# A change to a kernel

A Trainium2 kernel in raw Bass. Each change is traced through the code before it is run; then its result is given, and at the end why.

## The inputs

From the reference program:

~~~python
D_MODEL = 1024
BATCH = 1
SEQ = 256
DEPTH = 1
CONV_DIM = 1024
CONV_WIDTH = 3
DIFF_HEADS = 8
DIFF_HEAD_DIM = 64
DIFF_V_DIM = 2 * DIFF_HEAD_DIM
Q_BLOCK = 128
N_BUCKETS = 32
MAX_DISTANCE = 128
MEM_LEN = 256
CROSS_HEADS = 4
CROSS_HEAD_DIM = D_MODEL // CROSS_HEADS
PEER_HEADS = 8
N_KEYS = 128
N_EXPERTS = N_KEYS * N_KEYS
PEER_TOPK = 16
PEER_DK = 256
PEER_DK_HALF = PEER_DK // 2
PEER_CHUNK = 128
IN_SPLITS = [CONV_DIM, CONV_DIM, CONV_DIM,
             DIFF_HEADS * 2 * DIFF_HEAD_DIM,
             DIFF_HEADS * 2 * DIFF_HEAD_DIM,
             DIFF_HEADS * DIFF_V_DIM,
             D_MODEL, D_MODEL]
IN_COLS = sum(IN_SPLITS)
DEPTH_2 = 2
N_A = DEPTH_2 // 2
N_B = DEPTH_2 - N_A
HEAD_DIM = 64
MIX_WIDTH = D_MODEL
MEM_HEADS = 4
MEM_WIDTH = MEM_HEADS * HEAD_DIM
MAIN_WIDTH = MIX_WIDTH - MEM_WIDTH
POOL_WINDOWS = (2, 4, 8, 16)
POOL_GROUPS = len(POOL_WINDOWS)
POOL_GROUP_DIM = MAIN_WIDTH // POOL_GROUPS
SWA_Q_HEADS = MAIN_WIDTH // HEAD_DIM
WINDOW = 128
def setup_inputs(seed=0):
    out = dict(first_inputs(seed))
    for name, value in second_inputs(seed + 1).items():
        if name != "x":
            out[name + "_2"] = value
    return out
def setup_inputs(seed=0):
    import zlib
    import numpy as np
    out = dict(_drawn_inputs(seed))
    spreads = {}
    factors = {'lambda_q1': 5.273,
     'lambda_k2': 8.0,
     'subln_g': 6.29,
     'norm_cross_g': 8.0,
     'norm_mem_g': 8.0,
     'norm_ffn_g': 8.0,
     'w_pq': 3.941,
     'sub_keys': 3.964,
     'peer_u': 4.354,
     'peer_v': 3.938,
     'norm_mix_2': 4.254,
     'pool_scale_2': 4.228,
     'kv_norm_2': 8.0,
     'k_norm_2': 8.0,
     'q_norm_2': 23.104,
     'mem_norm_2': 8.0,
     'mem_q_norm_2': 8.0,
     'mem_k_norm_2': 8.0,
     'sinks_2': 64.0,
     'norm_mlp_2': 5.459}
    for name, (base, spread) in spreads.items():
        noise = np.random.default_rng([zlib.crc32(name.encode()), seed]).standard_normal(out[name].shape)
        drawn = base * np.exp(spread * noise) if base else spread * noise
        out[name] = __import__('jax').numpy.asarray(drawn.astype(out[name].dtype))
    for name, factor in factors.items():
        out[name] = (out[name] * factor).astype(out[name].dtype)
    return out
~~~

## The kernel

This version passes the check below. Parts that the changes do not touch are left out, as marked.

~~~python
import math
from contextlib import ExitStack
import numpy as np
import concourse.bass as bass
from concourse import mybir
F32 = mybir.dt.float32
F32R = mybir.dt.float32r
I32 = mybir.dt.int32
U32 = mybir.dt.uint32
ALU = mybir.AluOpType
ACT = mybir.ActivationFunctionType
AX = mybir.AxisListType
P = 128
D = 1024
S = 256
KC = D // P
TB = S // P
CW = 512
HEADS = 8
HD = 64
CROSS_HEADS = 4
BUCKETS = 32
MAX_DISTANCE = 128
PH = 8
TOPK = 16
NKEYS = 128
PAIRS = PH * TOPK
# ... lines 28 to 31 left out
POOL_GROUP = SWA_HEADS * HD // len(POOL_WINDOWS)
# ... lines 33 to 35 left out
HW = CW // 2
BIAS_ROW = 3 * P
RAW = 3
HI = 3
# ... lines 40 to 46 stand in the diff
TURN_FIRST = ("cross", "memb")
VEC = {}
for _name, _n in [("mix", 8), ("cross", 8), ("mem", 8), ("ffn", 8), ("mixa", 8), ("mixb", 8), ("mlpa", 8),
                  ("mlpb", 8), ("kv", 8), ("mem2a", 8), ("mem2b", 8), ("conv", 24), ("subln", 1),
# ... lines 51 to 54 left out
CHUNKS = (["q", "q", "k", "k", "v", "v", "cx", "cx", "cc", "cc", "cb", "cb", "gc", "gc", "ga", "ga"]
# ... lines 56 to 62 left out
MEMORY = ("mkva", "mkvb")
PAIRED = ("q", "k", "cx", "ck", "cq", "upa", "upb")
FIRST_CHUNK = {"mix": CHUNKS.index("q"), "mem": CHUNKS.index("ck"), "cross": CHUNKS.index("cq"),
               "ffn": CHUNKS.index("pq"), "mem2": CHUNKS.index("mkva"), "mixa": CHUNKS.index("ina"),
               "mlpa": CHUNKS.index("upa"), "mixb": CHUNKS.index("kvb"), "mlpb": CHUNKS.index("upb")}
# ... lines 68 to 81 stand in the diff
        turn.append(uses[s])
        before.append(held[s])
        uses[s] += 1
        held[s] = n
    return slot, turn, before
SLOT, TURN, BEFORE = ring()
# ... lines 88 to 91 left out
def plan():
    lin, last, misc, early = {}, {}, {}, {}
    lin_uses, misc_uses = [0] * 4, [0] * 4
    def place(where, uses, key, bank=None):
        bank = len(where) % 4 if bank is None else bank
        where[key] = 4 * uses[bank] + bank
        uses[bank] += 1
    half = wide = 0
# ... lines 100 to 133 left out
    def m(*name):
        place(misc, misc_uses, name, len(misc) % 2 if name[0] == "sc" else None)
# ... lines 136 to 142 left out
        for key in between:
# ... lines 144 to 163 left out
    attention("diff", HEADS, 2, 1)
    m("subm")
    for j in range(4):
        m("sub", j)
# ... lines 168 to 176 stand in the diff
    for i, l in enumerate("ab"):
        place(misc, misc_uses, ("mkr", l), i)
    norm("mixa")
    m("mqr", "a")
# ... lines 181 to 191 left out
def build(nc, x_in, mem_in, mem2_in, wstream, experts, vecs_in, bc_in, final_g, rel_in, keys_in, pool_in,
          consts_in, onehot_in, cnt_in, scratch, out):
    LIN, LAST, MISC, EARLY = plan()
    ctx = ExitStack()
    with ctx:
# ... lines 197 to 199 left out
        def sem(name):
            sems[name] = ctx.enter_context(nc.semaphore(name))
            return sems[name]
        raw = sb("raw", [P, RAW, KC, HW])
        w_hi = sb("w_hi", [P, HI, KC, HW], F32R)
        w_lo = sb("w_lo", [P, LO, KC, HW], F32R)
# ... lines 206 to 208 left out
        op_hi, op_lo = op[:, 0], op[:, 1]
# ... lines 210 to 220 left out
        def part(at, *shape):
            n = int(np.prod(shape))
            v = arena[:, at:at + n]
            if len(shape) == 2:
                v = v.rearrange("p (a b) -> p a b", a=shape[0])
            if len(shape) == 3:
                v = v.rearrange("p (a b c) -> p a b c", a=shape[0], b=shape[1])
            if len(shape) == 4:
                v = v.rearrange("p (a b c d) -> p a b c d", a=shape[0], b=shape[1], c=shape[2])
            return v
# ... lines 231 to 246 left out
        k_cross = part(2048, KC, S)
        v_cross = part(4096, TB, D)
        q_cross = part(6144, KC, S)
        sq = part(14336, KC, S)
        junk = part(16384, KC, S)
# ... lines 252 to 261 stand in the diff
        pool_w = part(6656, 2 * len(POOL_BLOCKS), P)
        mq_half = part(8448, 2, 2, S)
        sq2 = part(11520, KC, S)
        raw2 = part(13568, KC, S)
        q_swa = part(0, 2, KC, S)
# ... lines 267 to 296 left out
        mem_hi = op_hi[:, 0], op_hi[:, 1]
        mem_lo = op_lo[:, 1], op_lo[:, 0]
        mem_sq, mem_root = spare[:, 0:4, :], spare[:, 4:8, :]
        memory_banks = 4, 5
        diag = xn[:, 0, :].rearrange("p (s n) -> p s n", s=GSLOTS)
        expert = xn[:, 1, 0:256].rearrange("p (t n) -> p t n", t=TB).bitcast(I32)
        weight = xn[:, 1, 256:512].rearrange("p (t n) -> p t n", t=TB)
# ... lines 304 to 312 left out
        bank_pairs = [ctx.enter_context(nc.psum_tensor(f"banks{i}", [P, 2, 512], F32)) for i in range(4)]
        banks = [bank_pairs[i // 2][:, i % 2, :] for i in range(8)]
        raw_in = [sem(f"raw_in{i}") for i in range(RAW)]
        hi_ready = sem("hi_ready")
        lo_ready = sem("lo_ready")
# ... lines 318 to 323 left out
        half_done = sem("half_done")
# ... lines 325 to 332 left out
        ident_in = sem("ident_in")
        vecs_in_s = sem("vecs_in_s")
        bc_in_s = sem("bc_in_s")
        row_in = sem("row_in")
# ... lines 337 to 343 stand in the diff
        slope_diags = sem("slope_diags")
        late_windows = sem("late_windows")
        memory_roots = sem("memory_roots")
        swa_out = sem("swa_out")
# ... lines 348 to 372 left out
        experts_ready = sem("experts_ready")
        gathered = [sem(f"gathered{i}") for i in range(GSLOTS)]
# ... lines 375 to 384 left out
        row_free = sem("row_free")
        acc_used = sem("acc_used")
        count = {}
        def chain(eng, ins, s):
            count[id(s)] = count.get(id(s), 0) + 1
            ins.then_inc(s, 1)
            eng.wait_ge(s, count[id(s)])
# ... lines 392 to 394 left out
        def lin_bank(key):
            return banks[LIN[key] % 4]
        def misc_bank(key):
            return banks[4 + MISC[key] % 4]
        def wait_lin(eng, key):
            if key in EARLY:
                eng.wait_ge(first_block_done, EARLY[key])
            else:
                eng.wait_ge(half_done, LAST[key])
        def wait_misc(eng, key):
            eng.wait_ge(misc_full, MISC_ORDER[key] + 1)
        def empty_lin(ins, key):
            ins.then_inc(lin_free[LIN[key] % 4], 1)
        def empty_misc(ins, key):
            ins.then_inc(misc_free[MISC[key] % 4], 1)
        def lin_emptied(eng, key):
            eng.wait_ge(lin_free[LIN[key] % 4], LIN[key] // 4 + 1)
        def misc_emptied(eng, key):
            eng.wait_ge(misc_free[MISC[key] % 4], MISC[key] // 4 + 1)
# ... lines 414 to 444 left out
        def point(eng, name):
            eng.wait_ge(ready, POINTS.index(name) + 1)
# ... lines 447 to 451 left out
        def window_parts(t):
            first, last = t * P // POOL_GROUP, (t * P + P - 1) // POOL_GROUP
# ... lines 454 to 456 left out
        def _(sp):
            def load(n):
                r, landed = raw[:, SLOT[n], :, :], raw_in[SLOT[n]]
                if CHUNKS[n // 2] in WIDE:
                    at = n % 2 * 4 * HW
# ... lines 462 to 465 left out
                sp.dma_start(r, wstream[STREAM[n]].rearrange("p (a b) -> p a b", a=KC)).then_inc(landed, 16)
            for tb in range(TB):
                sp.dma_start(x[:, tb, :], x_in[tb * P:(tb + 1) * P, :]).then_inc(x_in_s[tb], 16)
            load(0)
# ... lines 470 to 477 stand in the diff
                if n == 2 * CHUNKS.index("ina"):
                    point(sp, "kmem_b")
                if n == 2 * CHUNKS.index("ina") + 1:
                    sp.wait_ge(gathered[GSLOTS - 1], 16 * (TB * PAIRS // GSLOTS))
                load(n)
            for j in range(4):
                lin_emptied(sp, ("downb", j))
                tb, c = j % 2, slice(j // 2 * CW, (j // 2 + 1) * CW)
                sp.dma_start(out[tb * P:(tb + 1) * P, c], x[:, tb, c]).then_inc(out_s, 16)
            sp.wait_ge(out_s, 64)
        @block.gpsimd
        def _(pool):
            pool.memset(small[:, 14:16], -0.5).then_inc(pool_chain, 1)
            pool.wait_ge(pool_chain, 1)
            def rstd(n, tb=None):
                _, _, ms, rs = stats(n)
                c = slice(0, TB) if tb is None else slice(tb, tb + 1)
                at = roots_before(n if tb is None else (n, tb))
                pool.wait_ge(mean_sq, at + 1)
# ... lines 497 to 499 left out
            for k in range(TB * PAIRS):
                if k % TOPK == 0:
                    pool.wait_ge(experts_ready, k // TOPK + 1)
# ... lines 503 to 506 left out
                pool.wait_ge(row_free, k + 1)
                at = k % PAIRS
                pool.indirect_dma_start(
                    rows[:, k % GSLOTS, :], None, experts,
                    bass.IndirectOffsetOnAxis(ap=expert[:, k // PAIRS, at:at + 1], axis=0))\
                    .then_inc(gathered[k % GSLOTS], 16)
            rstd("final", 1)
            rstd("mixa", 1)
            done = [1]
            def step(ins):
                done[0] += 1
                ins.then_inc(pool_chain, 1)
                pool.wait_ge(pool_chain, done[0])
            pool.wait_ge(pool_in_s, 32)
            w0, w1 = win[:, 0], win[:, 1]
            for t in (3, 4):
# ... lines 523 to 529 left out
                for lo, hi, group in window_parts(t):
                    ins = pool.tensor_tensor(w0[lo:hi, t, :], sums[group + 1][lo:hi, t, :], cnt[lo:hi, t, :], ALU.mult)
# ... lines 532 to 549 left out
        def _(act):
            act.dma_start(consts[:, :], consts_in[:, 0:3 * P + TOPK]).then_inc(ident_in, 16)
# ... lines 552 to 555 left out
            halves = [0]
            def high_parts(upto):
                for n in range(halves[0], min(upto, NHALF)):
                    act.wait_ge(raw_in[SLOT[n]], 16 * (TURN[n] + 1))
                    if n >= HI:
                        act.wait_ge(half_done, n - HI + 1)
                    act.activation(w_hi[:, n % HI, :, :], raw[:, SLOT[n], :, :], ACT.Copy).then_inc(hi_ready, 1)
                halves[0] = max(halves[0], upto)
# ... lines 564 to 573 left out
            def high_rows(n, gain_, buf, k=0, tiles=range(4)):
                for j in tiles:
# ... lines 576 to 578 left out
                    for f in range(2):
                        t = 2 * j + f
                        e = act.activation(op_hi[:, buf, t, :], misc_bank(("xT", n, j))[:, f * S:(f + 1) * S], ACT.Copy,
                                           scale=gain(gain_)[:, t:t + 1])
                    e.then_inc(norm_hi, 1)
            def squares_and_rows(n, weight, buf):
# ... lines 585 to 589 left out
                for c in range(2):
                    high_parts(LAST[(weight, 2 * c)] + 2)
                    square(c, 0)
                    if c == 0:
# ... lines 594 to 600 stand in the diff
            def sum_squares_of_sum(n, weight):
                for c in range(2):
                    high_parts(LAST[(weight, 2 * c)] + 2)
                    for tb in range(TB):
                        lin_emptied(act, (weight, 2 * c + tb))
                        at = slice(c * CW, (c + 1) * CW)
# ... lines 607 to 609 left out
            def exps(kind, u):
# ... lines 611 to 620 left out
                for qb in range(TB):
                    n = seen_keys(kind, qb)
                    scale = {}
                    if kind == "cross":
                        scale = dict(scale=roots_of("cross")[:, qb:qb + 1])
                    if kind in ("mema", "swa", "memb"):
                        scale = dict(scale=query_inv.rearrange("p a b -> p (a b)")[:, query_at(kind, u, qb)])
# ... lines 628 to 633 left out
            def turned(kind, i):
# ... lines 635 to 637 left out
                elif i >= 2:
                    wait_misc(act, ("O", kind, i - 2))
# ... lines 640 to 669 left out
            def copy_lin(key, dst, scale=None):
                product(key)
                src = lin_bank(key)
                if len(dst.shape) == 3:
                    src = src.rearrange("p (a b) -> p a b", a=2)
                e = act.activation(dst, src, ACT.Copy, scale=scale) if scale is not None \
                    else act.activation(dst, src, ACT.Copy)
                empty_lin(e, key)
# ... lines 678 to 749 left out
            sum_squares("mem2", xn)
            for j in range(4):
                copy_lin(("cv", j), v_cross[:, j % 2, j // 2 * CW:(j // 2 + 1) * CW])
            squares_and_rows("cross", "mixo", 1)
            for j in range(4):
# ... lines 755 to 784 stand in the diff
                act.activation(gact[:, s:s + 2], dots[:, s:s + 2], ACT.Gelu,
                               scale=stats("ffn")[3][:, k // PAIRS:k // PAIRS + 1]).then_inc(gelu_ready, 1)
                act.wait_ge(gelu_ready, k // 2 + 2)
                act.wait_ge(row_free, k + 2)
                for e in range(2):
                    at = k % PAIRS + e
                    act.activation(wact[:, s + e:s + e + 1], gact[:, s + e:s + e + 1], ACT.Copy,
                                   scale=weight[:, k // PAIRS, at:at + 1]).then_inc(wact_ready, 1)
# ... lines 793 to 798 left out
            def high_block(tb, j):
                for f in range(2):
                    t = 2 * j + f
                    e = act.activation(op_hi[:, 0, t, tb * P:(tb + 1) * P],
                                       misc_bank(("xT", "mixa", j))[:, f * S + tb * P:f * S + (tb + 1) * P], ACT.Copy,
                                       scale=gain("mixa")[:, t:t + 1])
                return e
            def memory_high(l, j):
                key = ("xT", "mem2" + "ab"[l], j)
                wait_misc(act, key)
                if l == 1 and j == 0:
                    act.wait_ge(hf_ready, 2)
                for f in range(2):
                    t = 2 * j + f
                    e = act.activation(mem_hi[l][:, t, :], misc_bank(key)[:, f * S:(f + 1) * S], ACT.Copy,
                                       scale=gain("mem2" + "ab"[l])[:, t:t + 1])
                e.then_inc(norm_hi, 1)
            def take_memory(l, c):
                act.wait_ge(half_done, LAST[("mkv" + "ab"[l], c)])
# ... lines 818 to 823 left out
            def root_memory(l):
                key = ("mkr", "ab"[l])
                wait_misc(act, key)
                empty_misc(act.activation(mem_root[:, 2 * l:2 * l + 2, :],
# ... lines 828 to 858 stand in the diff
                        top_exps((n + AHEAD) // PH, (n + AHEAD) % PH)
                    weigh_rows(n * TOPK + j)
                    memory_work(n * TOPK + j)
                    if n == TB * PH - 1 and j == 10:
# ... lines 863 to 897 left out
            def pool_high(g, j):
                t = 3 * g + j
                wait_misc(act, ("pool", g, j))
                act.activation(op_hi[:, 1, t, :], misc_bank(("pool", g, j))[:, 0:S], ACT.Copy,
                               scale=gain("pool")[:, t:t + 1]).then_inc(pool_hi, 1)
            def take_queries(key, t, dst, gain_):
# ... lines 904 to 906 left out
                for c in range(2):
                    lo, hi = c * HD, (c + 1) * HD
# ... lines 909 to 949 left out
            def memory_means():
                key = ("qr", 3)
                wait_misc(act, key)
                empty_misc(act.activation(query_root[:, 3, :], misc_bank(key)[:, 0:8], ACT.Identity,
                                          bias=small[:, 9:10]), key)
# ... lines 955 to 966 left out
        def _(pe):
            state = {"half": 0, "misc": 0}
            def fill_misc(key):
                assert MISC_ORDER[key] == state["misc"], key
                state["misc"] += 1
                j = MISC[key]
                if j >= 4:
                    pe.wait_ge(misc_free[j % 4], j // 4)
                return misc_bank(key)
            def lin_bank_free(key):
                j = LIN[key]
                if j >= 4:
                    pe.wait_ge(lin_free[j % 4], j // 4)
            def half_chunk(by_feature, src, hi_made=None, lo_made=None, first=True, last=True, between=None,
                           amid=None):
                n = state["half"]
                state["half"] += 1
                name = CHUNKS[n // 2]
                i = CHUNKS[:n // 2].count(name)
                key = (name, 2 * (i % 2 if name.startswith("down") else i) + n % 2)
                if first:
                    lin_bank_free(key)
                hi, lo = w_hi[:, n % HI, :, :], w_lo[:, n % LO, :, :]
                pe.wait_ge(hi_ready, n + 1)
                for ks in (range(4), range(4, KC)) if amid else (range(KC),):
                    if amid and ks[0]:
                        amid()
                    for r in range(2):
                        if r and between:
                            between()
                        for turn, (w, a) in enumerate(((hi, op_hi), (lo, op_hi), (hi, op_lo))):
                            if r == 0 and turn == 1:
                                pe.wait_ge(lo_ready, n + 1)
                            for kc in ks:
                                if r == 0 and turn == 0 and hi_made:
                                    hi_made(kc)
                                if r == 0 and turn == 2 and lo_made:
                                    lo_made(kc)
                                part_, tokens_ = slice(r * P, (r + 1) * P), slice(r * HW, (r + 1) * HW)
                                start = turn == 0 and kc == 0 and first and (r == 0 or last and not amid)
                                stop = turn == 2 and kc == KC - 1 and last
                                l, m = (w[:, kc, part_], a[:, src, kc, :]) if by_feature \
                                    else (a[:, src, kc, part_], w[:, kc, :])
                                mm = pe.matmul(lin_bank(key)[:, tokens_], l, m, start=start, stop=stop,
                                               skip_group_check=bool(amid) or not (first and last))
                mm.then_inc(half_done, 1)
# ... lines 1013 to 1128 left out
            def normed(n, k=0):
                def made(s):
                    return lambda kc: kc % 2 or pe.wait_ge(s, norm_pairs(n, k) + kc // 2 + 1)
                return dict(hi_made=made(norm_hi), lo_made=made(norm_lo))
# ... lines 1133 to 1246 left out
            last_turns = product_and_norm(0, "mixo", "cross", hi_made=merged_made(merged_hi),
                                          lo_made=merged_made(merged_lo))
# ... lines 1249 to 1253 left out
            for t in range(KC):
                lin_emptied(pe, ("ck", t))
                lin_emptied(pe, ("cq", t))
            attention("cross", CROSS_HEADS, 1, 2,
                      lambda h, qb: [(q_cross[:, 2 * h + e, qb * P:(qb + 1) * P], k_cross[:, 2 * h + e, :])
                                     for e in range(2)],
# ... lines 1260 to 1271 stand in the diff
                        mm = pe.matmul(token_rows[tb][:, kc // 4, kc % 4 * P:(kc % 4 + 1) * P],
                                       half[:, 1, kc, tb * P:(tb + 1) * P].bitcast(F32), ident,
# ... lines 1274 to 1299 stand in the diff
                    for f in range(2):
                        at = (2 * j + f) * P
                        mm = pe.matmul(misc_bank(("xT", "mixa", j))[:, f * S + tb * P:f * S + (tb + 1) * P],
                                       src[:, at:at + P], root_diag[:, tb, :], start=True, stop=True,
                                       skip_group_check=True)
                    mms.append(mm)
                return mms
            def memory_turns(l):
                for j in range(4):
                    b = fill_misc(("xT", "mem2" + "ab"[l], j))
# ... lines 1310 to 1317 stand in the diff
                            at = (2 * j + f) * P
                            mm = pe.matmul(b[:, f * S + tb * P:f * S + (tb + 1) * P], mem_rows[:, tb, at:at + P],
                                           mem_diag[:, tb, :], start=True, stop=True, skip_group_check=True)
                        if tb == TB - 1:
# ... lines 1322 to 1352 stand in the diff
                pe.wait_ge(memory_taken, 3 + l)
                pe.matmul(b, mean64, mem_sq[:, 2 * l:2 * l + 2, :], start=True, stop=True).then_inc(misc_full, 1)
# ... lines 1355 to 1375 stand in the diff
                    s = k % GSLOTS
                    at = k % PAIRS
                    pe.wait_ge(diag_ready, k + 1)
                    for n in range(2):
# ... lines 1380 to 1386 stand in the diff
                        for j in range(4):
                            fill_misc(("xT", "mixa", j))
                        pe.wait_ge(root_ready, TB * ROOTED.index("mixa") + 1)
                        turn_block(0, x[:, 0, :])[-1].then_inc(early_turned, 1)
            def mlp(l, last_turns, next_norm=None):
                paired_half(0, amid=last_turns, **normed("mlp" + l))
# ... lines 1393 to 1403 left out
            pe.wait_ge(root_ready, TB * ROOTED.index("mixa") + 2)
# ... lines 1405 to 1407 left out
            def query_means(key, t0):
                b = fill_misc(key)
                for tb in range(TB):
                    for f in range(2):
                        at = 4 * tb + 2 * f
# ... lines 1413 to 1486 left out
        def _(dve):
# ... lines 1488 to 1492 left out
            def signalled():
                dve.wait_ge(dve_chain, count[id(dve_chain)])
            halves = [0]
            def low_parts(upto):
                for n in range(halves[0], min(upto, NHALF)):
                    dve.wait_ge(hi_ready, n + 1)
                    if n >= LO:
                        dve.wait_ge(half_done, n - LO + 1)
                    dve.tensor_tensor(w_lo[:, n % LO, :, :], raw[:, SLOT[n], :, :],
                                      w_hi[:, n % HI, :, :].bitcast(F32), ALU.subtract).then_inc(lo_ready, 1)
                halves[0] = max(halves[0], upto)
# ... lines 1504 to 1523 left out
            def low_row(n, gain_, buf, j, k=0, last=True):
                dve.wait_ge(norm_hi, norm_pairs(n, k) + j + 1)
                for f in range(2):
                    t = 2 * j + f
                    ins = dve.scalar_tensor_tensor(op_lo[:, buf, t, :], misc_bank(("xT", n, j))[:, f * S:(f + 1) * S],
# ... lines 1529 to 1550 left out
            def add_piece(weight, j, times=None):
# ... lines 1552 to 1555 left out
                if times is None:
                    ins = dve.tensor_tensor(xs, lin_bank(key), xs, ALU.add)
                else:
                    ins = dve.scalar_tensor_tensor(xs, lin_bank(key), times[:, tb:tb + 1], xs, ALU.mult, ALU.add)
# ... lines 1560 to 1575 left out
            def maxima(kind, u, bias_ap=None, sink=None):
# ... lines 1577 to 1581 left out
                if bias_ap is not None:
                    for qb in range(TB):
                        n = seen_keys(kind, qb)
                        ins = dve.tensor_tensor(prob[:, r, qb, 0:n], b[:, qb, 0:n], bias_ap[:, S - n:S], ALU.add)
# ... lines 1586 to 1596 left out
                    ins = dve.tensor_tensor(nmax[:, r, :], nmax[:, r, :], stats("cross")[3], ALU.mult)
# ... lines 1598 to 1707 left out
            for j in range(2):
                at = 2 * j * HD
                do(dve.tensor_tensor(bc[:, at:at + HD], bc[:, at:at + HD], bc[:, at + HD:at + 2 * HD], ALU.mult))
                dve.tensor_reduce(small[:, j:j + 1], bc[:, at:at + HD], AX.X, ALU.add).then_inc(lam_sums, 1)
# ... lines 1712 to 1773 left out
            dve.wait_ge(half_done, LAST[("ga", 3)])
# ... lines 1775 to 1787 left out
            for j in range(4):
# ... lines 1789 to 1795 left out
                hi, lo = op_hi[:, 0, 2 * j:2 * j + 2, :], op_lo[:, 0, 2 * j:2 * j + 2, :]
                dve.tensor_copy(hi, g).then_inc(merged_hi, 1)
                dve.wait_ge(merged_hi, j + 1)
                dve.tensor_tensor(lo, g, hi.bitcast(F32), ALU.subtract).then_inc(merged_lo, 1)
            rs = add_and_take("mixo", "cross", "cross", 1)
            do(dve.tensor_scalar(rs, rs, (D // CROSS_HEADS) ** -0.5, None, ALU.mult))
            sum_tiles("cq", range(3), q_cross)
            sum_tiles("cq", (3,), q_cross, 1)
            low_parts(LAST[("cq", 7)] + 2)
            attention("cross", CROSS_HEADS, 1, 2, lambda u: {},
# ... lines 1806 to 1819 stand in the diff
                at = slice(h * TOPK, (h + 1) * TOPK)
                step(dve.tensor_copy(half_score, score[:, tb, 2 * h:2 * h + 2, :]))
                for r in range(2):
                    k0 = 8 * r
# ... lines 1824 to 1853 left out
                dve.scalar_tensor_tensor(expert[:, tb, at], found[:, 0, :], float(NKEYS), found[:, 1, :],
                                         ALU.mult, ALU.add).then_inc(experts_ready, 1)
                dve.wait_ge(top_exp, turn + 1)
# ... lines 1857 to 1859 left out
            def mean_of_block(n, tb, at):
                _, ss, ms, _ = stats(n)
                dve.wait_ge(squares, squares_of("ffn") + at)
                dve.tensor_scalar(ms[:, tb:tb + 1], ss[:, tb:tb + 1], 1.0 / D, 1e-6, ALU.mult, ALU.add)\
                   .then_inc(mean_sq, 1)
            def dot_row(k):
                s = k % GSLOTS
                if k % 2 == 0:
                    dve.wait_ge(gelu_ready, max(k - GSLOTS, -2) // 2 + 2)
                dve.wait_ge(gathered[s], (k // GSLOTS + 1) * 16)
# ... lines 1870 to 1872 left out
            def add_rows(tb):
                dve.wait_ge(row_free, GSLOTS + (tb + 1) * PAIRS)
# ... lines 1875 to 1877 left out
            def memory_low(l, j):
                key = ("xT", "mem2" + "ab"[l], j)
                dve.wait_ge(norm_hi, norm_pairs("mem2", l) + j + 1)
                if j == 0:
                    dve.wait_ge(hf_ready, 2) if l == 0 else dve.wait_ge(half_done, LAST[("mkva", 1)])
                for f in range(2):
                    t = 2 * j + f
                    ins = dve.scalar_tensor_tensor(mem_lo[l][:, t, :], misc_bank(key)[:, f * S:(f + 1) * S],
                                                   gain("mem2" + "ab"[l])[:, t:t + 1], mem_hi[l][:, t, :].bitcast(F32),
                                                   ALU.mult, ALU.subtract)
                ins.then_inc(norm_lo, 1)
                dve.wait_ge(norm_lo, norm_pairs("mem2", l) + j + 1)
                dve.sem_inc(misc_free[MISC[key] % 4], 1)
            def norm_memory(l):
                misc_emptied(dve, ("mkr", "ab"[l]))
                r = mem_root[:, 2 * l:2 * l + 2, :]
                do(dve.reciprocal(r, r))
# ... lines 1895 to 1917 stand in the diff
                    if left:
                        k = left.pop(0)
                        dot_row(k)
                        memory_work(k)
# ... lines 1922 to 1935 stand in the diff
                    mean_of_block("final", 0, 1)
                if n == PH + 3:
                    dve.wait_ge(gfin_in, 16)
                    dve.wait_ge(rstd_s, roots_before(("final", 0)) + 1)
# ... lines 1940 to 1947 left out
            def low_block(tb, j):
                for f in range(2):
                    t, c = 2 * j + f, slice(tb * P, (tb + 1) * P)
                    ins = dve.scalar_tensor_tensor(op_lo[:, 0, t, c],
# ... lines 1952 to 1967 left out
            dve.wait_ge(squares, squares_of("ffn") + 4)
# ... lines 1969 to 1975 left out
            for j in range(4):
# ... lines 1977 to 1979 left out
                dve.sem_inc(misc_free[MISC["xT", "mixa", j] % 4], 1)
# ... lines 1981 to 1990 left out
            def windows(t, point_=None):
# ... lines 1992 to 1997 left out
                ins = dve.tensor_tensor(w0[:, t, :], w0[:, t, :], u_pool[:, t, :], ALU.subtract)
# ... lines 1999 to 2037 left out
            def mlp(l):
# ... lines 2039 to 2041 left out
                for g in range(4):
                    if g < 2:
                        sum_tiles("up" + l, range(6) if g == 0 else range(6, 16), hidden)
                    dve.wait_ge(hidden_ready, 16 * "ab".index(l) + 4 * (g + 1))
# ... lines 2046 to 2145 left out
    keys = i["sub_keys"][0].transpose(3, 1, 0, 2).reshape(P, -1)
# ... lines 2147 to 2163 left out
~~~

## The check

Each version is built for the chip and then run in the instruction-level simulator with its race detector on. The run must end, and the outputs must be finite and agree with the reference within bounds. A version can fail by a data race, a semaphore race, a deadlock, NaN or inf, wrong values, a read of memory that it has not written, or a refusal by the build. The simulator fills memory that was never written with NaN and refuses most reads of bytes that still belong to an earlier tile. The race detector takes semaphore waits and drains, with what follows from them, as order. Queue order serves between TensorE's matmuls and transposes, except in the row-tile case below; on another engine it does not order a compute instruction's write after an earlier compute instruction's read, whatever the distance. It also counts as data races, when nothing orders them, two engines on one PSUM bank and 32-partition quadrant, reads included; two matmuls from different row tiles of one tiling mode into one bank and quadrant; and two Pool instructions in which different Q7 cores both read or both write the same 16 partitions, the cores being counted from each operand's start partition. A wait on an engine's compute instruction covers its earlier compute instructions. Most reads of SBUF or PSUM bytes last written under another tensor's name are refused, padding included.

## Change 1, to the kernel above

~~~diff
--- before.py
+++ after.py
@@ -40,7 +40,6 @@
 LO = 2
 GSLOTS = 8
 AHEAD = 2
-EARLY_SLOTS = 5
 EXP_AT = 12
 SWA_ORDER = [h for j in range(SWA_TILES) for h in (6 * (j // 3) + j % 3, 6 * (j // 3) + 3 + j % 3)]
 POOL_BLOCKS = [(0, 0), (1, 0), (0, 1), (1, 1), (2, 1), (1, 2), (2, 2)]
@@ -68,14 +67,14 @@
 STREAM = list(range(NHALF))
 _at = 2 * CHUNKS.index("ina")
 STREAM[_at:_at + 4] = [_at + 3, _at, _at + 1, _at + 2]
-SPARE = 2 * CHUNKS.index("mkva") % RAW
+SPARE = 2 * CHUNKS.index("pq") % RAW
 def ring():
-    first, later = 2 * CHUNKS.index("mkva"), 2 * CHUNKS.index("ina")
+    first, later = 2 * CHUNKS.index("pq"), 2 * CHUNKS.index("ina")
     slot, turn, before = [], [], []
     uses, held = [0] * RAW, [None] * RAW
     for n in range(NHALF):
         if n == first:
-            uses[SPARE] += 1
+            uses[SPARE] += 2
             held[SPARE] = None
         s = n % RAW if n < first else (SPARE + 1 + (n - first) % 2) % RAW if n < later else (SPARE + n - later) % RAW
         slot.append(s)
@@ -168,9 +167,8 @@
     norm("cross")
     attention("cross", CROSS_HEADS, 1, 2)
     norm("ffn")
-    for tb in range(TB):
-        for j in range(4):
-            m("sc", tb, j)
+    for h in range(PH):
+        m("sc", h)
     for l in "ab":
         for j in range(4):
             place(misc, misc_uses, ("xT", "mem2" + l, j), j % 2)
@@ -252,10 +250,10 @@
         sub_mean = part(6144, S)[0:HEADS, :]
         sub_root = part(6400, S)[0:HEADS, :]
         sub_step = part(6656, S)[0:HEADS, :]
-        q_peer = part(12288, 2 * PH, S)
-        keys = part(10240, 2 * PH, NKEYS)
+        keys = raw[:, SPARE, :, :].rearrange("p a (b k) -> p (a b) k", b=2)
         rows = part(0, GSLOTS, 2 * D)
         score = part(16384, TB, 2 * PH, NKEYS)
+        staged = [part(at, 2, S) for at in 2 * [19456, 19968] + 2 * [16384, 16896]]
         u_pool = part(0, SWA_TILES, S)
         win = part(2048, 2, SWA_TILES, S)
         cnt = part(5120, SWA_TILES, S)
@@ -337,7 +335,7 @@
         bias_out = sem("bias_out")
         bias_spread = sem("bias_spread")
         bias_in = sem("bias_in")
-        keys_in_s = sem("keys_in_s")
+        scores_ready = sem("scores_ready")
         gfin_in = sem("gfin_in")
         pool_in_s = sem("pool_in_s")
         alibi_in = sem("alibi_in")
@@ -470,8 +468,11 @@
             sp.wait_ge(ident_in, 16)
             sp.wait_ge(vecs_in_s, 16)
             for n in range(1, NHALF):
-                if n == 2 * CHUNKS.index("mkva"):
+                if n == 2 * CHUNKS.index("pq"):
                     sp.wait_ge(lo_ready, n + 1 - RAW)
+                    sp.dma_start(keys, keys_in.rearrange("p (a b) -> p a b", a=2 * PH)).then_inc(raw_in[SPARE], 16)
+                if n == 2 * CHUNKS.index("mkvb"):
+                    misc_emptied(sp, ("sc", PH - 1))
                     sp.dma_start(mem_rows, mem2_in.rearrange("(t p) d -> p t d", p=P)).then_inc(raw_in[SPARE], 16)
                 if BEFORE[n] is not None:
                     sp.wait_ge(lo_ready, BEFORE[n] + 1)
@@ -594,7 +595,7 @@
                         high_parts(LAST[(weight, 2)] + 1)
                     high_rows(n, n, buf, 0, range(2 * c, 2 * c + 2))
                     square(c, 1)
-                high_parts(LAST[(weight, 3)] + HI)
+                high_parts(LAST[(weight, 3)] + (2 if n == "ffn" else HI))
             def roots_of(n):
                 act.wait_ge(rstd_s, roots_before(n) + 1)
                 return stats(n)[3]
@@ -755,30 +756,45 @@
                 high_parts(LAST[("cq", 2 * j)] + 2)
             attention("cross", CROSS_HEADS, 1, 2)
             squares_and_rows("ffn", "co", 1)
-            wait_misc(act, ("O", "cross", CROSS_HEADS - 1))
-            act.dma_start(keys[:, :, :], keys_in.rearrange("p (a b) -> p a b", a=2 * PH)).then_inc(keys_in_s, 16)
             def top_exps(tb, h):
                 act.wait_ge(top_exp_in, h + (tb * PH + 1))
                 act.activation(top_e, top_less, ACT.Exp, accum_out=hsum).then_inc(top_exp, 1)
-            def copy_scores(tb, j):
-                wait_misc(act, ("sc", tb, j))
-                e = act.activation(score[:, tb, 4 * j:4 * j + 4, :],
-                                   misc_bank(("sc", tb, j)).rearrange("p (a b) -> p a b", a=4), ACT.Copy,
-                                   scale=roots_of("ffn")[:, tb:tb + 1])
-                empty_misc(e, ("sc", tb, j))
+            def stage_queries(h):
+                if h >= 4:
+                    act.wait_ge(experts_ready, 2 * (h % 2) + 2)
+                wait_lin(act, ("pq", h))
+                e = act.activation(staged[h], lin_bank(("pq", h)).rearrange("p (a b) -> p a b", a=2), ACT.Copy)
+                empty_lin(e, ("pq", h))
+            def copy_scores(h):
+                wait_misc(act, ("sc", h))
+                for tb in range(TB):
+                    e = act.activation(score[:, tb, 2 * h:2 * h + 2, :],
+                                       misc_bank(("sc", h))[:, tb * S:(tb + 1) * S].rearrange("p (a b) -> p a b", a=2),
+                                       ACT.Copy, scale=roots_of("ffn")[:, tb:tb + 1])
+                    if tb == 0:
+                        e.then_inc(scores_ready, 1)
+                empty_misc(e, ("sc", h))
             act.sem_inc(gelu_ready, 1)
-            for j in range(8):
-                copy_lin(("pq", j), q_peer[:, 2 * j:2 * j + 2, :])
-                if j == 1:
-                    copy_scores(0, 0)
-                if j in (4, 6):
-                    copy_scores(0, j // 2 - 1)
-                if j in (3, 5):
-                    high_parts(LAST["pq", j] + 2)
-                    top_exps(0, (j - 3) // 2)
-            copy_scores(0, 3)
-            for j in range(4):
-                copy_scores(1, j)
+            stage_queries(0)
+            copy_scores(0)
+            top_exps(0, 0)
+            high_parts(LAST[("pq", 2)])
+            stage_queries(1)
+            copy_scores(1)
+            high_parts(LAST[("pq", 3)])
+            top_exps(0, 1)
+            stage_queries(2)
+            copy_scores(2)
+            def query_work(k):
+                h = 3 + k // TOPK
+                if h >= PH:
+                    return
+                if k % TOPK == 2 and h > 3:
+                    high_parts(LAST[("pq", h)])
+                if k % TOPK == 8:
+                    stage_queries(h)
+                if k % TOPK == 12:
+                    copy_scores(h)
             def weigh_rows(k):
                 s = k % GSLOTS
                 act.wait_ge(dot_ready, k + 2)
@@ -828,31 +844,36 @@
                                           misc_bank(key).rearrange("p (a b) -> p a b", a=2), ACT.Sqrt,
                                           bias=small[:, 9:10]), key)
             def memory_work(k):
-                if k in (42, 44, 46, 48):
-                    memory_high(0, (k - 42) // 2)
-                if k == 70:
+                query_work(k)
+                if k == 66:
+                    high_parts(LAST[("mkva", 0)])
+                if k == 80:
+                    high_parts(LAST[("mkva", 1)])
+                if k in (86, 88, 90, 92):
+                    memory_high(0, (k - 86) // 2)
+                if k == 114:
                     high_parts(LAST[("mkvb", 0)])
-                if k == 72:
+                if k == 116:
                     take_memory(0, 0)
-                if k == 84:
+                if k == 128:
                     take_memory(0, 1)
-                if k == 86:
+                if k == 130:
                     high_parts(LAST[("mkvb", 1)])
-                if k in (88, 90, 92, 94):
-                    memory_high(1, (k - 88) // 2)
-                if k == 104:
+                if k in (132, 134, 136, 138):
+                    memory_high(1, (k - 132) // 2)
+                if k == 148:
                     act.wait_ge(norm_lo, norm_pairs("mem2", 1) + 4)
                     square_memory(0)
-                if k == 116:
+                if k == 160:
                     take_memory(1, 0)
                     square_memory(1)
-                if k == 126:
+                if k == 170:
                     take_memory(1, 1)
-                if k == 200:
-                    high_parts(LAST[("mkvb", 1)] + 1)
-                if k == 136:
+                if k == 180:
                     root_memory(0)
                     root_memory(1)
+                if k == 220:
+                    high_parts(LAST[("mkvb", 1)] + 1)
             for n in range(TB * PH):
                 for j in range(0, TOPK, 2):
                     if j == EXP_AT and n + AHEAD < TB * PH:
@@ -1260,12 +1281,42 @@
                       lambda h: [lambda kb, e=e: v_cross[:, kb, (2 * h + e) * P:(2 * h + e + 1) * P]
                                  for e in range(2)])
             last_turns = product_and_norm(0, "co", "ffn", hi_made=lambda kc: misc_emptied(pe, ("O", "cross", kc // 2)))
-            def scores_of_keys(tb, j):
-                b = fill_misc(("sc", tb, j))
-                for n in range(4):
-                    mm = pe.matmul(b[:, n * P:(n + 1) * P], q_peer[:, 4 * j + n, tb * P:(tb + 1) * P],
-                                   keys[:, 4 * j + n, :], start=True, stop=True)
+            def scores_of_keys(h):
+                lin_emptied(pe, ("pq", h))
+                b = fill_misc(("sc", h))
+                for tb in range(TB):
+                    for c in range(2):
+                        at = (2 * tb + c) * P
+                        mm = pe.matmul(b[:, at:at + P], staged[h][:, c, tb * P:(tb + 1) * P], keys[:, 2 * h + c, :],
+                                       start=True, stop=True, skip_group_check=True)
                 mm.then_inc(misc_full, 1)
+            def stepped_half(key, by_feature, a_hi, a_lo, bank, hooks, size):
+                n = state["half"]
+                state["half"] += 1
+                assert LAST[key] == n + 1
+                hi, lo = w_hi[:, n % HI, :, :], w_lo[:, n % LO, :, :]
+                if key in LIN:
+                    lin_bank_free(key)
+                pe.wait_ge(hi_ready, n + 1)
+                done = 0
+                for r in range(2):
+                    part_, tokens_ = slice(r * P, (r + 1) * P), slice(r * HW, (r + 1) * HW)
+                    for turn, (w, a) in enumerate(((hi, a_hi), (lo, a_hi), (hi, a_lo))):
+                        if r == 0 and turn == 1:
+                            pe.wait_ge(lo_ready, n + 1)
+                        for kc in range(KC):
+                            if hooks and r == 0 and turn == 0:
+                                hooks["hi_made"](kc)
+                            if hooks and r == 0 and turn == 2:
+                                hooks["lo_made"](kc)
+                            left, right = (w[:, kc, part_], a[:, kc, :]) if by_feature else (a[:, kc, part_], w[:, kc, :])
+                            mm = pe.matmul(bank[:, tokens_], left, right, start=(turn == 0 and kc == 0),
+                                           stop=(turn == 2 and kc == KC - 1))
+                            done += 1
+                            if done == 48:
+                                mm.then_inc(half_done, 1)
+                            if done % size == 0:
+                                yield
             def token_rows_of(tb):
                 for kc in range(KC):
                     for k, half in enumerate((op_hi, op_lo)):
@@ -1274,26 +1325,13 @@
                                        start=(k == 0), stop=(k == 1))
                 mm.then_inc(hf_ready, 1)
             half_chunk(True, 1, amid=last_turns, **normed("ffn"))
-            half_chunk(True, 1)
+            pe.wait_ge(raw_in[SPARE], 16 * SLOT[:2 * CHUNKS.index("pq")].count(SPARE) + 16)
+            scores_of_keys(0)
+            pe.sem_inc(row_free, GSLOTS)
             token_rows_of(0)
-            for j in range(2):
-                lin_emptied(pe, ("pq", j))
-            pe.wait_ge(keys_in_s, 16)
-            pe.sem_inc(row_free, EARLY_SLOTS)
-            scores_of_keys(0, 0)
-            for n in range(2, 8):
+            for h in (1, 2):
                 half_chunk(True, 1)
-                if n in (4, 6):
-                    for j in (n - 2, n - 1):
-                        lin_emptied(pe, ("pq", j))
-                    scores_of_keys(0, n // 2 - 1)
-            for j in (6, 7):
-                lin_emptied(pe, ("pq", j))
-            scores_of_keys(0, 3)
-            for j in range(4):
-                scores_of_keys(1, j)
-            wait_misc(pe, ("sc", 1, 3))
-            pe.sem_inc(row_free, GSLOTS - EARLY_SLOTS)
+                scores_of_keys(h)
             def turn_block(tb, src):
                 mms = []
                 for j in range(4):
@@ -1310,8 +1348,7 @@
                     if l and j < 2:
                         pe.wait_ge(memory_taken, j + 1)
                     if j == 0 and l == 0:
-                        first = 2 * CHUNKS.index("mkva")
-                        pe.wait_ge(raw_in[SPARE], 16 * SLOT[:first].count(SPARE) + 16)
+                        pe.wait_ge(raw_in[SPARE], 16 * SLOT[:2 * CHUNKS.index("pq")].count(SPARE) + 32)
                         pe.wait_ge(root_ready, TB * ROOTED.index("mem2") + TB)
                     for tb in range(TB):
                         for f in range(2):
@@ -1322,31 +1359,9 @@
                             mm.then_inc(misc_full, 1)
                         yield
             def memory_half(l, c):
-                n = state["half"]
-                state["half"] += 1
-                assert LAST[("mkv" + "ab"[l], c)] == n + 1
-                hi, lo = w_hi[:, n % HI, :, :], w_lo[:, n % LO, :, :]
-                b = banks[memory_banks[c]]
                 misc_emptied(pe, ("xT", "mem2" + "ab"[l], 2 + c))
-                pe.wait_ge(hi_ready, n + 1)
-                done = normed("mem2", l)
-                for r in range(2):
-                    part_, tokens_ = slice(r * P, (r + 1) * P), slice(r * HW, (r + 1) * HW)
-                    for turn, (w, a) in enumerate(((hi, mem_hi[l]), (lo, mem_hi[l]), (hi, mem_lo[l]))):
-                        if r == 0 and turn == 1:
-                            pe.wait_ge(lo_ready, n + 1)
-                        for kc in range(KC):
-                            if c == 0 and r == 0 and turn == 0:
-                                done["hi_made"](kc)
-                            if c == 0 and r == 0 and turn == 2:
-                                done["lo_made"](kc)
-                            left, right = (w[:, kc, part_], a[:, kc, :]) if c == 0 else (a[:, kc, part_], w[:, kc, :])
-                            mm = pe.matmul(b[:, tokens_], left, right, start=(turn == 0 and kc == 0),
-                                           stop=(turn == 2 and kc == KC - 1))
-                            if r == 1 and turn == 2 and kc == KC - 1:
-                                mm.then_inc(half_done, 1)
-                            if kc % 4 == 3:
-                                yield
+                yield from stepped_half(("mkv" + "ab"[l], c), c == 0, mem_hi[l], mem_lo[l], banks[memory_banks[c]],
+                                        None if c else normed("mem2", l), 4)
             def memory_means(l):
                 pe.wait_ge(head_sq, l + 1)
                 b = fill_misc(("mkr", "ab"[l]))
@@ -1355,21 +1370,30 @@
             turns_a, turns_b = memory_turns(0), memory_turns(1)
             halves_a = memory_half(0, 0), memory_half(0, 1)
             halves_b = memory_half(1, 0), memory_half(1, 1)
+            query_halves = [stepped_half(("pq", h), True, op_hi[:, 1], op_lo[:, 1], lin_bank(("pq", h)), None, 8)
+                            for h in range(3, PH)]
+            def query_work(k):
+                h = 3 + k // TOPK
+                if h < PH and k % TOPK < 6:
+                    next(query_halves[h - 3])
+                if h < PH and k % TOPK == 10:
+                    scores_of_keys(h)
             def memory_work(k):
-                if 40 <= k < 48:
+                query_work(k)
+                if 84 <= k < 92:
                     next(turns_a)
-                if 56 <= k < 68:
+                if 100 <= k < 112:
                     next(halves_a[0])
-                if 68 <= k < 80:
+                if 112 <= k < 124:
                     next(halves_a[1])
-                if 86 <= k < 94:
+                if 130 <= k < 138:
                     next(turns_b)
-                if 100 <= k < 112:
+                if 144 <= k < 156:
                     next(halves_b[0])
-                if 112 <= k < 124:
+                if 156 <= k < 168:
                     next(halves_b[1])
-                if k in (130, 132):
-                    memory_means((k - 130) // 2)
+                if k in (174, 176):
+                    memory_means((k - 174) // 2)
             for tb in range(TB):
                 sums = row_sums[tb]
                 for k in range(tb * PAIRS, (tb + 1) * PAIRS):
@@ -1380,7 +1404,7 @@
                         mm = pe.matmul(sums[:, n, :], diag[:, s, :], rows[:, s, D + n * CW:D + (n + 1) * CW],
                                        start=(at == 0), stop=(at == PAIRS - 1), skip_group_check=True)
                     mm.then_inc(row_free, 1)
-                    if k == 2 * TOPK:
+                    if k == 5 * TOPK - 2:
                         token_rows_of(1)
                     memory_work(k)
                     if k == TB * PAIRS - 8:
@@ -1806,14 +1830,12 @@
                       lambda h: (0, P, 0, slice(2 * h, 2 * h + 2), 2 * S))
             add_and_take("co", "ffn", "ffn", 1)
             STEPS = 22
-            def top_experts(tb, h, dot=None, upto=0):
+            def top_experts(tb, h, dot=None):
                 turn = h + tb * PH
                 steps = [0]
                 def step(ins):
                     steps[0] += 1
                     ins.then_inc(top_chain, 1)
-                    if steps[0] in (4, 9, 14, 19) and upto:
-                        low_parts(min(halves[0] + 1, upto))
                     if dot:
                         dot()
                     dve.wait_ge(top_chain, turn * STEPS + steps[0])
@@ -1895,23 +1917,30 @@
                 at_point(dve.scalar_tensor_tensor(memk[:, l, :, :], memk[:, l, :, :], gain("mkn" + "ab"[l]), r,
                                                   ALU.mult, ALU.mult), "kmem_" + "ab"[l])
             def memory_work(k):
-                if k in (45, 47, 49, 51):
-                    memory_low(0, (k - 45) // 2)
-                if k == 76:
+                h = 4 + k // TOPK
+                if k % TOPK == 8 and h < PH:
+                    low_parts(LAST[("pq", h)])
+                if k == 72:
+                    low_parts(LAST[("mkva", 0)])
+                if k == 84:
+                    low_parts(LAST[("mkva", 1)])
+                if k in (89, 91, 93, 95):
+                    memory_low(0, (k - 89) // 2)
+                if k == 120:
                     low_parts(LAST[("mkvb", 0)])
-                if k == 88:
+                if k == 132:
                     low_parts(LAST[("mkvb", 1)])
-                if k in (91, 93, 95, 97):
-                    memory_low(1, (k - 91) // 2)
-                if k in (140, 142):
-                    norm_memory((k - 140) // 2)
-                if k == 204:
+                if k in (135, 137, 139, 141):
+                    memory_low(1, (k - 135) // 2)
+                if k in (184, 186):
+                    norm_memory((k - 184) // 2)
+                if k == 224:
                     low_parts(LAST[("mkvb", 1)] + 1)
-            low_parts(LAST[("pq", 1)] + 1)
-            misc_emptied(dve, ("sc", 0, 0))
+            low_parts(LAST[("pq", 1)])
             for h in range(AHEAD):
-                top_experts(0, h, None, LAST[("pq", 5 + 2 * h)] + h)
-            low_parts(LAST[("pq", 7)])
+                dve.wait_ge(scores_ready, h + 1)
+                top_experts(0, h)
+                low_parts(LAST[("pq", 2 + h)])
             for n in range(TB * PH):
                 left = list(range(n * TOPK, (n + 1) * TOPK))
                 def dot():
@@ -1922,14 +1951,14 @@
                 if n % PH == 0:
                     dve.wait_ge(hf_ready, n // PH + 1)
                 m = n + AHEAD
-                if m < TB * PH and m % 2 == 0:
-                    misc_emptied(dve, ("sc", m // PH, m % PH // 2))
+                if m < PH:
+                    dve.wait_ge(scores_ready, m + 1)
+                elif m < TB * PH:
+                    misc_emptied(dve, ("sc", m % PH))
                 if m < TB * PH:
                     top_experts(m // PH, m % PH, dot)
                 while left:
                     dot()
-                if n == 0:
-                    low_parts(LAST[("pq", 7)] + 2)
                 if n == PH:
                     add_rows(0)
                 if n == PH + 1:
~~~

### Trace

1. The hunks in order.
   - Constants: `EARLY_SLOTS` goes.
   - Ring: `SPARE` and `first` move from "mkva" to "pq", and the spare's use count gains 2 instead of 1.
   - Plan: eight score keys `("sc", h)` replace `("sc", tb, j)`.
   - Memory: `keys` becomes a view of `raw[:, SPARE]`, `q_peer` goes, and `staged` is four arena ranges used twice.
   - Semaphores: `keys_in_s` goes, `scores_ready` comes.
   - SP: keys load before the first "pq" half, and `mem_rows` loads before "mkvb".
   - ACT: the high parts after "ffn" drop to 2, with `stage_queries`, `copy_scores(h)`, `query_work` and new k values.
   - PE: `scores_of_keys(h)`, `stepped_half`, interleaved query halves and moved memory work.
   - DVE: low parts rescheduled, with waits on `scores_ready`.

2. Chunk counts. `LAST[("pq", h)]` with `half_chunk` keys (name, 2*i + n%2) gives eight "pq" halves, 0 to 7, so four "pq" chunks. Let F = 2*CHUNKS.index("pq"). Then `LAST[("pq",h)]` = F+h+1, as `assert LAST[key] == n + 1` demands. The "mkva" halves are F+8 and F+9, "mkvb" F+10 and F+11, and "ina" starts at F+12, assuming the order in `MEMORY` and `FIRST_CHUNK`.

3. Ring slots. SPARE = F % 3. For n from F up to `later` the slot is (SPARE+1+(n-F)%2)%3, so F takes SPARE+1, the slot last held by F-2. F+1 takes SPARE+2, held by F-1. The spare's last holder is F-3. SP waits `lo_ready >= n + 1 - RAW` = F-2, so the low part of F-3 is done and its reads of raw are over; it follows `hi_ready`, so ACT's read is over too. Keys land after that. The later spare user has turn count(SPARE)+2, matching two loads (keys, mem_rows). Keys wait `16*count + 16` and mem rows `+ 32` agree.

4. Can the mem_rows load overwrite keys too early? At n = F+10 SP executes `misc_emptied(sp, ("sc", PH - 1))`. That release comes from ACT after `copy_scores(7)`, which follows PE's matmuls through `misc_full`. So keys reads are done. Does it stall the stream? `load(F+10)` comes after copy_scores(7), at k = 4*16+12 = 76 on ACT. PE's memory turn 0 needs mem_rows at k=84. ACT needs raw half F+10 at `high_parts(LAST[("mkvb",0)])` = F+11 at k=114. No cycle there.

5. Order of waits on raw_in[SPARE]: the two increments of 16 are ordered, since mem_rows is issued after PE's wait on keys led to sc 7. The keys wait is met only by the first full 16.

6. Initial ACT. `squares_and_rows("ffn", "co", 1)` makes halves F and F+1 high. For n=F+1 it waits `half_done >= F-1`, and for n=F `half_done >= F-2`; both are "co" halves (F-4..F-1), whose completion PE reaches. The wait of F+1 covers half F-2, index n-HI, needing the third "co" half. The two waits stand in the column loop; no trouble.

7. `stage_queries(0)` waits for half F. PE: `half_chunk` F needs hi F+1 and lo F+1. By `low_parts(LAST[("pq",1)])` = up to F+2 DVE has made lo of F and F+1; n=F+1 waits `half_done >= F+1-2+1` = F. All "co" halves end; holds. `wait_lin(act, ("pq",0))`: a key in EARLY would wait on `first_block_done`, whose lines are left out; amid F is incremented at its end.

8. `scores_of_keys(0)` waits lin_emptied pq 0, keys, and fill_misc. fill_misc asserts `MISC_ORDER[key] == state["misc"]`. MISC_ORDER comes from the order in `plan` or placement; PE fills sc 0..7, then xT mem2a, b and mkr. sc 7 is filled at k = 74, before turns_a at 84. The second pairing in plan is xT mem2a, xT mem2b, then mkr a, b, and PE at 174 follows turns_b at 137. The order agrees. "sc" alternates `len(misc) % 2` on banks 4 and 5.

9. Memory banks: `memory_banks = 4, 5`, so memory halves and turns share with sc. turns_a's fills wait misc_free from sc 6, 7. Row sums and token rows occupy other banks; their lines are left out. But "pq" halves now go on during the row loop: `lin_bank(("pq", h))` for h=3..7 is in banks 0..3. Formerly all pq ended before the row loop. `row_sums` at `sums[:, n, :]` needs 2 banks, and `token_rows` needs 2 banks per tb. If lin banks cycle 0..3, these must share with row sums or token rows. Lines 100 to 133, where lin is placed, are left out and unchanged. The LIN placement for "pq" is not printed.

10. Old order tells where token_rows sat. The old PE ran `token_rows_of(0)` after the pq 0 and 1 halves, and `token_rows_of(1)` at k == 32, with pq 2..7 in between. So token_rows[0] was live alongside pq 2..7, whose lin banks must avoid it even then. Scores also ran on misc 4, 5. With sums written from k=0 only after the pq halves in the old code, row_sums could have shared pq's banks; token_rows(1) moved from 32 to 78 suggests that token_rows[1]'s banks are pq's: pq 7's last step is k=69, sc 7 at 74, and 78 follows. row_sums[0] must therefore lie outside. The eight banks: misc 4, 5, token_rows[0], token_rows[1], row_sums. That needs pq on one pair, token_rows[0] on another and row_sums[0] on a third, with 4, 5 the last pair. This is consistent if pq is placed on two banks; the printed lines do not decide it.

11. Is pq bank reuse waited? `stepped_half` calls `lin_bank_free(key)`, which waits the previous release. `query_halves` is a list of generators; `lin_bank(("pq", h))` is only indexing. 48 matmuls, size 8, gives 6 yields; k%16 <6 gives 6 nexts. The `half_done` increment is on matmul 48. All good. For memory, 48/4 = 12 yields and 12 nexts. memory_half's wait `misc_emptied` xT (2+c) runs at first next, 100 and 112.

12. token_rows_of(1) at k=78 overwrites a pq bank: would PE wait ACT's read? `scores_of_keys(7)` ran `lin_emptied(pe, ("pq", 7))` and 6 earlier. It closes. The hf_ready wait by DVE for n=8 (`hf_ready >= 2`) lies after 78; DVE dot rows to 127 do not depend. ACT's memory_high at l=1 waits hf 2; DVE's memory_low l=0 at k=89 waits hf_ready 2, and PE passes 78 first.

13. mem_hi[0] = op_hi[:,0], and pq reads op_hi[:,1], op_lo[:,1]. mem_lo[0] = op_lo[:,1] is written at DVE k=89 after hf_ready 2, which PE issues at 78 after all pq halves. It closes. memory_high(0) writes op_hi[:,0] at 86; token_rows read `half[:, 1, ...]`, and op_hi[:,0]'s last readers were "co" halves. Fine.

14. Staged areas: h=0,1 at 19456, h=2,3 at 19968, h=4,5 at 16384, h=6,7 at 16896. The list `2 * [19456, 19968] + 2 * [16384, 16896]` in fact gives 19456, 19968, 19456, 19968, 16384, 16896, 16384, 16896, correcting the previous sentence. Score is 16384 to 16384+2*16*128=20480. Score tb, key pair 2h covers 16384 + tb*2048 + h*256, 256 wide. 19456 is tb=1 h=4,5; 19968 is tb=1 h=6,7. staged[0], [2] lie on score(1, 4..5), staged[1], [3] on (1, 6..7). staged[4], [6] lie on score(0, 0..1), staged[5], [7] on (0, 2..3).

15. staged[2] overwrites staged[0]: ACT passed wait_misc(sc 0) in copy_scores(0), so PE has read it. copy_scores(4) writes score (1,4) at 19456..19712, over staged[2], which sc 2 has read. copy_scores(6) writes 19968 over staged[3], read by sc 3. For staged[4] (h=4): `experts_ready >= 2*(0)+2` = 2, so top_experts of 0 and 1 are done, and score(0,0..1) consumed into half_score. For h=5: `2*1+2` = 4, heads 2, 3 done. h=6: 2, and staged[4] read by sc 4, passed. h=7: 4. All cover.

16. Does waiting experts_ready 4 at ACT k = 2*16+8 = 40 deadlock? top_experts m=3 runs on DVE at n=1, rows 16..31; it needs scores 3, at ACT k=12, and top_exp at `j == EXP_AT`. ACT at n=1, j=12 issues top_exps for n+2 = 3. k=40 follows. For m=2 at n=0: DVE needs scores_ready 3, given before the loop. top_exps(2) on ACT at n=0, j=12 after weigh_rows(10): does it need DVE dots? Dots are interleaved, STEPS 22, and `left` gives 16 rows within 22 steps; the wait for top_exp is near the end of top_experts. ok. For m=3, n=1: DVE waits scores_ready 4 before its dot rows 16..31; ACT copy_scores(3) is in `memory_work(12)`, after weigh_rows(12), which needs `dot_ready` k+2 = 14 only, given in n=0. But `row_free >= k+2`... on ACT is diag slots; row_free starts with GSLOTS=8, so it means PE finished rows k+2-8. PE sums row k needs diag_ready, then query_work: sc 3 at k=10 needs staged 3 at ACT k=8 (lin pq 3 half done at PE k=5). ACT at k=8 precedes weigh of row 10. PE at k=10 needs diag_ready 11; ACT weigh_rows(10) comes after stage at 8 — ok, and ACT copy_scores at k=12 needs PE past 10. ACT's weigh_rows(12) waits row_free 14, i.e. PE rows to 5. No cycle.

17. PE stepped half h=3 at k=0 needs hi and lo of F+3. ACT: `high_parts(LAST[("pq",3)])` before stage_queries(2) makes F+3, waiting half_done F+1. DVE: after top_experts(0,1), `low_parts(LAST[("pq", 3)])` covers lo F+3. Top_experts(0,0) needs scores_ready 1 and top_exps(0,0): then `low_parts(pq 2)` = F+2, needing hi F+3rd count, ACT after top_exps(0,0): fine. top_experts(0,1) needs scores 2: PE half F+1 uses lo F+1 given. copy_scores(1) then high pq 3 waits half_done >= F+1; fine. DVE pq 3 lo waits half_done F+2, given. PE h=2 half needs lo F+2: given before top_experts(0,1). No cycle.

18. h=4: ACT high at k%16==2 with h=4, k=18; DVE low at k=8 with h = 4, waiting hi F+5 at DVE row 8. hi F+5 comes at ACT k=18, which needs DVE dot rows 18+2=20. DVE at k=8 has `h = 4 + k // TOPK` = 4, `low_parts(LAST[("pq",4)])` = upto F+5, so n = F+4 waits `hi_ready >= F+5`. ACT's query_work: `h = 3 + k // TOPK`; k=18 gives h=4 and raises the count to F+5. ACT reaches k=18 only after `weigh_rows(18)`, whose first lines are `act.wait_ge(dot_ready, k + 2)` = 20. DVE is blocked after dot_row(8), so dot_ready is about 9 or 10. ACT is blocked at weigh_rows(10).

19. Are there other high_parts before? Between: after `stage_queries(2)` high_parts stops at `LAST[("pq",3)]` = F+4, and `k == 2` with `h > 3` is not met at k=2. So hi F+4 (the fifth half) is not made. Checking DVE's `memory_work(k)`: it is called with k after `dot_row(k)`, k being a popped global row. `k % TOPK == 8 and h < PH` at k=8 gives h=4. And `low_parts` has the loop over n up to F+5 exclusive, i.e. n=F+4 unless LAST["pq",h] is F+h, not F+h+1.

20. LAST by usage: `assert LAST[key] == n + 1`, n the half's index; so LAST[pq 4] = F+5 and n=F+4 for key ("pq", 4). The key's number equals the half only if "pq" half h is F+h, as `2*i + n%2` states. Is `by row` the ACT row also ahead? ACT's loop: `for j in range(0, TOPK, 2)`, `weigh_rows(n*TOPK+j)`, `memory_work(n*TOPK+j)`. k=18 is n=1, j=2. Weigh_rows(18) precedes it. dot_ready's meaning: row count plus a possible initial increment; it would need 20. Dot row 8 gives at most 9, or 10 with one primer. The primer would have to be ten for it to pass; gelu over `dots[:, s:s+2]` needs rows 18, 19, so it cannot be.

21. The other low-part pairs: DVE k=72 for mkva 0 after ACT 66, 84 after 80, 120 after 114, 132 after 130, 224 after 220; those precede correctly. For pq, DVE k=24 gives h=5, ACT k=34. The ACT formula with h>3 is one block late against DVE's `4 + k // TOPK`. PE needs half 4 at k=16, yet ACT makes it at k=18: `pe.wait_ge(hi_ready, F+5)` at PE k=16 and ACT at k=18 waits row_free 20 for weigh_rows(18) = PE rows through 11. That side is fine by the slots. Only DVE's is early.

22. Rechecking the DVE order: at DVE k=8 the wait sits inside top_experts(0,2)'s dots; ACT at weigh_rows(8) needs rows 8, 9. dot_row(8) done, row 9 not. ACT waits there with `dot_ready, 10`. ACT cannot reach 18 before DVE moves.

23. Forecast: DVE waits on `hi_ready` for half F+4, while ACT, which makes it at k=18, waits for dot rows that DVE issues after that wait. This is met on every schedule, early in the row loop, before any new PSUM or arena overlap is in question. The run is expected to hang. The hidden lin placement is the weaker doubt.

Verdict before the run: it deadlocks (chance of passing: 6 in 100).

### Result

The version deadlocked.

~~~text
DeadlockException: Deadlock detected!
simulate(): machine quiescent with 30 timeline(s) still parked — deadlock:
  Core 0: ACT waits for DVE, DVE waits for ACT.
  Core 0: ACT is stuck at I-2029 (Activation, kernel.py:801): dot_ready (Sem182) is 9 and must be >= 10. DVE I-15121 (ISA, kernel.py:1893) would add 1, but comes 4 instructions after I-12585, where DVE is stuck; 246 more instructions would add to it.
  Core 0: DVE is stuck at I-12585 (EventSemaphore, just before kernel.py:1525): hi_ready (Sem103) is 64 and must be >= 65. ACT I-2093 (Activation, kernel.py:563) would add 1, but comes 44 instructions after I-2029, where ACT is stuck; 89 more instructions would add to it.
  Core 0: PL is stuck at I-457 (RegisterMove, just 
~~~

## Trying a fix

Steps 18 to 22 found this: `hi_ready` at 64, needing 65, is DVE's `low_parts` for pq 4 at k=8; `dot_ready` at 9, needing 10, is ACT's `weigh_rows(8)`. ACT must make each high half one block earlier. The PL line is cut.

~~~diff
--- before.py
+++ after.py
@@ -790,6 +790,6 @@
                 if h >= PH:
                     return
-                if k % TOPK == 2 and h > 3:
-                    high_parts(LAST[("pq", h)])
+                if k % TOPK == 2 and h + 1 < PH:
+                    high_parts(LAST[("pq", h + 1)])
                 if k % TOPK == 8:
                     stage_queries(h)
~~~

ACT now makes pq 4 to 7 at k = 2, 18, 34 and 50, before DVE's low parts at 8, 24, 40 and 56. Each `half_done` wait is for the half three back, finished by then, so `w_hi` is free. No wait or count is added elsewhere. The main risk is a fault hidden by the hang: left-out bank placements, the eight early row slots, or `token_rows_of(1)` at 78. Chance of passing: 76 in 100.

The patched version passed the check.

The run confirms that the hang is gone and that nothing hidden behind it fails the check; the patched version was not run on a chip. The patch cures the fault with the change kept, adding no wait. "ACT must make" is too strong: DVE's low parts could be moved behind ACT's k=18 instead, which likely closes too. No run tested that. The bank placement rests on left-out lines.

## Why change 1 failed

The rule comes from the code: each engine's wait stood in program order in front of the increment that the other needed. Before the change all eight "pq" halves ran ahead of the row loop, so neither of their parts depended on dot rows. The Trainium skill's page on debugging hangs names unsatisfiable semaphore waits as a hang cause, so a chip would hang too (not run).

The trace in hindsight. The forecast of a hang was right. Steps 18 to 22 decided it, by the reported cause.

False words:
- Step 18, "ACT is blocked at weigh_rows(10)": it is `weigh_rows(8)`, waiting for 10 with 9 present; step 22 put this right.
- Step 20, "The primer would have to be ten": nine rows against 20 leave 11.
- Step 12, "DVE dot rows to 127 do not depend": `memory_low` at k=89 waits for `hf_ready` 2, so rows from 90 on come after it. The conclusion stands, since PE signals at k=78.
- Step 14, "h=0,1 at 19456": corrected there to h=0 and 2.
- Step 23, "before any new PSUM or arena overlap is in question": `stage_queries(2)` writes over `staged[0]` before the row loop, and PE steps the fourth "pq" half between the row matmuls from k=0. The forecast does not rest on it.

Steps 9 and 10 guessed bank placement from left-out lines. The patched version settles in the simulator the doubts about banks, the `staged` overlaps and the two spare-slot loads.

To carry over. When work is moved into row loops on several engines, compare for each item the row at which one engine waits with the row at which the other signals, and check whether reaching the signalling row needs later rows from the waiting engine.
